# A change to a kernel

A Trainium2 kernel in Tile. Each change is traced through the code before it is run; then its result is given, and at the end why.

## The inputs

From the reference program:

~~~python
D_MODEL = 1024
BATCH = 1
SEQ = 256
DEPTH = 2
N_A_LAYERS = (DEPTH + 1) // 2
N_C_LAYERS = DEPTH // 2
D_FF = 4 * D_MODEL
EPS = 1e-6
NEG = -1e30
CONV_WIDTH = D_MODEL // 2
CONV_GROUPS = 8
CONV_K = 3
MLA_HEADS = 8
MLA_NOPE = 64
MLA_ROPE = 32
MLA_V = 64
MLA_KV_RANK = 256
MLA_Q_RANK = 3 * MLA_KV_RANK
ROPE_THETA = 10000.0
MLA_Q_BLOCK = 128
A_IN = 3 * CONV_WIDTH + MLA_Q_RANK + MLA_KV_RANK + MLA_ROPE
A_MIX = CONV_WIDTH + MLA_HEADS * MLA_V
NSA_HEADS = 16
NSA_GROUPS = 4
NSA_REP = NSA_HEADS // NSA_GROUPS
NSA_DH = 64
CMP_LEN = 32
CMP_STRIDE = 16
SLC_LEN = 64
N_SEL = 16
WINDOW = 512
NSA_Q_BLOCK = 32
FORCE_BONUS = 1e4
KV_W = NSA_GROUPS * NSA_DH
C_MIX = NSA_HEADS * NSA_DH
C_IN = C_MIX + 6 * KV_W + 3 * NSA_HEADS
kernel_name = "hybrid_shortconv_mla_nsa_trunk"
_drawn_inputs = setup_inputs
def setup_inputs(seed: int = 0) -> dict:
    key = jax.random.key(seed)
    ks = jax.random.split(key, 24)
    nA, nC, D = N_A_LAYERS, N_C_LAYERS, D_MODEL
    gain = lambda k, shape: 1.0 + _normal(k, shape, 0.05)
    return {
        "x": _normal(ks[0], (BATCH, SEQ, D), 1.0),
        "norm_mix_pre": gain(ks[1], (DEPTH, D)),
        "norm_mix_post": gain(ks[2], (DEPTH, D)),
        "norm_mlp_pre": gain(ks[3], (DEPTH, D)),
        "norm_mlp_post": gain(ks[4], (DEPTH, D)),
        "mlp_w1": _normal(ks[5], (DEPTH, D, D_FF), D ** -0.5),
        "mlp_w2": _normal(ks[6], (DEPTH, D_FF, D), D_FF ** -0.5),
        "a_w_in": _normal(ks[7], (nA, D, A_IN), D ** -0.5),
        "a_conv_w": _normal(ks[8], (nA, CONV_K, CONV_WIDTH), CONV_K ** -0.5),
        "a_q_norm": gain(ks[9], (nA, MLA_Q_RANK)),
        "a_w_q_up": _normal(ks[10], (nA, MLA_Q_RANK, MLA_HEADS * (MLA_NOPE + MLA_ROPE)), MLA_Q_RANK ** -0.5),
        "a_kv_norm": gain(ks[11], (nA, MLA_KV_RANK)),
        "a_w_kv_up": _normal(ks[12], (nA, MLA_KV_RANK, MLA_HEADS * (MLA_NOPE + MLA_V)), MLA_KV_RANK ** -0.5),
        "a_w_out": _normal(ks[13], (nA, A_MIX, D), A_MIX ** -0.5),
        "c_w_in": _normal(ks[14], (nC, D, C_IN), D ** -0.5),
        "c_cmp_pe_k": _normal(ks[15], (nC, CMP_LEN, NSA_DH), 0.1),
        "c_cmp_w1_k": _normal(ks[16], (nC, CMP_LEN, NSA_DH, NSA_DH), (CMP_LEN * NSA_DH) ** -0.5),
        "c_cmp_w2_k": _normal(ks[17], (nC, NSA_DH, NSA_DH), NSA_DH ** -0.5),
        "c_cmp_pe_v": _normal(ks[18], (nC, CMP_LEN, NSA_DH), 0.1),
        "c_cmp_w1_v": _normal(ks[19], (nC, CMP_LEN, NSA_DH, NSA_DH), (CMP_LEN * NSA_DH) ** -0.5),
        "c_cmp_w2_v": _normal(ks[20], (nC, NSA_DH, NSA_DH), NSA_DH ** -0.5),
        "c_w_out": _normal(ks[21], (nC, C_MIX, D), C_MIX ** -0.5),
    }
def setup_inputs(seed=0):
    import zlib
    import numpy as np
    out = dict(_drawn_inputs(seed))
    spreads = {}
    factors = {'a_q_norm': 7.798, 'a_kv_norm': 4.996, 'c_cmp_pe_k': 8.0}
    for name, (base, spread) in spreads.items():
        noise = np.random.default_rng([zlib.crc32(name.encode()), seed]).standard_normal(out[name].shape)
        drawn = base * np.exp(spread * noise) if base else spread * noise
        out[name] = __import__('jax').numpy.asarray(drawn.astype(out[name].dtype))
    for name, factor in factors.items():
        out[name] = (out[name] * factor).astype(out[name].dtype)
    return out
~~~

## The kernel

This version passes the check below. Parts that the changes do not touch are left out, as marked.

~~~python
import heapq
from contextlib import ExitStack
import numpy as np
import concourse.bass as bass
import concourse.tile as tile
from concourse import mybir
from concourse._compat import with_exitstack
F32 = mybir.dt.float32
F32R = mybir.dt.float32r
AF = mybir.ActivationFunctionType
OP = mybir.AluOpType
AX = mybir.AxisListType
PSUM = bass.MemoryType.PSUM
P = 128
S = 256
D = 1024
EPS = 1e-6
NEG = -1e30
BIG = 3e38
A_HEADS = 8
C_HEADS = 16
GRP = 4
REP = 4
DH = 64
NCMP = 15
WB = 5
class Trunk:
    def __init__(self, ctx, tc, A, out):
        self.tc, self.nc, self.A, self.out = tc, tc.nc, A, out
        self.cp = ctx.enter_context(tc.tile_pool(name="consts", bufs=1))
        self.mp = ctx.enter_context(tc.tile_pool(name="main", bufs=1))
        self.wp = ctx.enter_context(tc.tile_pool(name="weights", bufs=1))
        self.pa = ctx.enter_context(tc.tile_pool(name="acc", bufs=2, space=PSUM))
        self.pt = ctx.enter_context(tc.tile_pool(name="trp", bufs=2, space=PSUM))
        self.pool_no = 0
        self.clk, self.pend, self.seq, self.busy = 0.0, [], 0, False
    def tick(self, ns):
        self.clk += ns
        if self.busy:
            return
        while self.pend and self.pend[0][0] <= self.clk:
            self.pop()
    def pop(self):
        _, _, fn = heapq.heappop(self.pend)
        was, self.busy = self.busy, True
        fn()
        self.busy = was
    def defer(self, ns, fn):
        heapq.heappush(self.pend, (self.clk + ns, self.seq, fn))
        self.seq += 1
    def need(self, ready):
        while not ready():
            self.pop()
    def flush(self):
        while self.pend:
            self.pop()
    def mm(self, ps, a, b, start, stop, passes=1):
        self.nc.tensor.matmul(ps, a, b, start=start, stop=stop)
        n = 1
        for d in b.shape[1:]:
            n *= d
# ... lines 62 to 68 stand in the diff
        self.mm(ps, xh, wl, False, False)
        self.mm(ps, xl, wh, False, stop)
    def pool(self, name, **kw):
        self.pool_no += 1
        return self.tc.tile_pool(name=f"{name}{self.pool_no}", bufs=1, reuse_waits="tile", **kw)
    def small(self, w, tag, bufs=4):
        return self.mp.tile([P, w], F32, name=tag, tag=tag, bufs=bufs)
    def scratch(self, tag):
        return self.mp.tile([P, 512], F32, name=tag, tag=tag, bufs={"sq": 1, "pst": 2}[tag])
    def trp(self):
        return self.pt.tile([P, 4, P], F32, name="tr", tag="tr", bufs=2)
    def rstd_of(self, ms, eps, name):
# ... lines 81 to 83 left out
        if isinstance(ms, tuple):
            nc.vector.tensor_scalar(e, ms[0], ms[1], eps, OP.add, OP.add)
        else:
            nc.vector.tensor_scalar(e, ms, eps, None, OP.add)
        nc.gpsimd.tensor_tensor(r, e, self.mhalf, op=OP.pow)
        return r
    def chunk(self, ap, k, n, pool_hi=False):
        nc = self.nc
        raw = self.wp.tile([P, 1024], F32, name="raw", tag="raw", bufs=4)[:, :k * n]
        nc.sync.dma_start(raw, ap)
        hi = self.wp.tile([P, 1024], F32R, name="whi", tag="whi", bufs=WB)[:, :k * n]
# ... lines 95 to 97 left out
        else:
            nc.scalar.activation(hi, raw, AF.Copy)
        nc.vector.tensor_tensor(lo, raw, hi.bitcast(F32), op=OP.subtract)
# ... lines 101 to 103 left out
    def xslice(self, x, t, kt):
        self.need(lambda: x[t][kt // 4] is not None)
# ... lines 106 to 114 left out
    def group_steps(self, x, wname, j, nkt, n, epi, side, k=2, order=(0, 1), cs=None, major="t"):
        if cs is None:
# ... lines 117 to 131 left out
    def split_scaled(self, hi, lo, src, gcol):
        nc = self.nc
        nc.scalar.activation(hi, src, AF.Copy, scale=gcol)
        nc.vector.scalar_tensor_tensor(lo, src, gcol, hi.bitcast(F32), OP.mult, OP.subtract)
    def transposed(self, src, q, gcols, res, new=None):
# ... lines 137 to 139 left out
        for i in range(4):
            kt = 4 * q + i
            self.tr(ps[:, i, :], src[:, kt * P:(kt + 1) * P])
# ... lines 143 to 146 left out
    def xnorm(self, t):
        ms = self.small(2, "ms")
        for i in range(2):
            self.nc.scalar.activation(self.scratch("sq"), self.X[t][:, i * 512:(i + 1) * 512], AF.Square,
                                      scale=1.0 / 32.0, accum_out=ms[:, i:i + 1])
        return self.rstd_of((ms[:, 0:1], ms[:, 1:2]), EPS, "rx")
    def square_sum(self, ms, i, src):
        self.nc.scalar.activation(self.scratch("sq"), src, AF.Square, scale=1.0 / 32.0, accum_out=ms[:, i:i + 1])
    def finish(self, t, accs, ms, gp, idx, x, rx):
        nc = self.nc
        r = self.rstd_of((ms[:, 0:1], ms[:, 1:2]), EPS, "rp")
        for i in range(2):
            sl = slice(i * 512, (i + 1) * 512)
            tmp = self.scratch("pst")
            nc.vector.scalar_tensor_tensor(tmp, accs[i], r, gp[:, sl], OP.mult, OP.mult)
            nc.vector.tensor_tensor(self.X[t][:, sl], self.X[t][:, sl], tmp, op=OP.add)
            if idx == 4:
                nc.sync.dma_start(self.out[t * P:(t + 1) * P, sl], self.X[t][:, sl])
            else:
                self.defer(3600.0 + 1300.0 * i, lambda i=i: self.transposed(
                    self.X[t], i, self.cols[:, 8 * idx:8 * idx + 8], x[t]))
# ... lines 168 to 170 left out
        g = self.mp.tile([P, D], F32, name="gpost", tag="gpost", bufs=1)
        self.nc.sync.dma_start(g, self.A["gpost"][i:i + 1, :].to_broadcast([P, D]))
        return g
    def two_sided(self, x, wname, nkt, fin, k=2, tail=4, head=None):
# ... lines 175 to 177 left out
        if head is not None:
# ... lines 179 to 182 left out
        def steps(c, cg, t, w):
            if ps[cg][t] is None:
                ps[cg][t] = self.acc(cg)
            for i in range(k):
                kt = c * k + i
                self.kstep(ps[cg][t], x, t, kt, w, i, (cg, t) not in begun, kt == nkt - 1)
                begun.add((cg, t))
# ... lines 190 to 205 left out
    def mlp(self, layer, x, rx, fin):
        nc, A = self.nc, self.A
        with self.pool("hid") as hp:
            gp = self.gain_post(2 * layer + 1)
            hid = [[None] * 8 for _ in range(2)]
            def epi_for(j):
                def epi(t, ps):
                    r = hp.tile([P, 512], F32, name="hr", tag="hr", bufs=2)
                    nc.scalar.activation(r, ps, AF.Relu, scale=rx[t])
                    s = hp.tile([P, 512], F32, name="hs", tag="hs", bufs=3)
                    nc.vector.tensor_tensor(s, r, r, op=OP.mult)
                    def later():
                        pt = self.trp()
                        for i in range(4):
                            self.tr(pt[:, i, :], s[:, i * P:(i + 1) * P])
                        h = hp.tile([P, 4, P], F32R, name=f"hh{t}_{j}")
                        l = hp.tile([P, 4, P], F32R, name=f"hl{t}_{j}")
                        nc.scalar.activation(h, pt, AF.Copy)
                        nc.vector.tensor_tensor(l, pt, h.bitcast(F32), op=OP.subtract)
                        hid[t][j] = (h, l)
                    self.defer(3500.0, later)
# ... lines 227 to 229 left out
            self.two_sided(hid, f"w2_{layer}", 32, lambda t, accs, ms: fin(t, accs, ms, gp))
    def mixer_a(self, x, rx, fin):
        nc, A = self.nc, self.A
        with ExitStack() as st:
            lp = st.enter_context(self.pool("la"))
            pp = st.enter_context(self.pool("laps", space=PSUM))
            qs = [lp.tile([P, A_HEADS, 96], F32, name=f"qs{t}") for t in range(2)]
            ks = [lp.tile([P, A_HEADS, 96], F32, name=f"ks{t}") for t in range(2)]
            vs = [lp.tile([P, A_HEADS, 64], F32, name=f"vs{t}") for t in range(2)]
            krr = [lp.tile([P, 32], F32, name=f"krr{t}") for t in range(2)]
            kin = [lp.tile([P, 32], F32, name=f"kin{t}") for t in range(2)]
            gcs = [lp.tile([P, 512], F32, name=f"gcs{t}") for t in range(2)]
            gbs = [lp.tile([P, 512], F32, name=f"gbs{t}") for t in range(2)]
            rope_t = lp.tile([P, 2, 2, 16], F32, name="rope")
            mask = lp.tile([P, 256], F32, name="mask")
            uT = lp.tile([P, 4, 2 + S], F32, name="uT")
# ... lines 246 to 248 left out
            with self.pool("lc") as cpool:
# ... lines 250 to 255 left out
                def epi_a(t, ps):
                    nc.scalar.activation(cqs[t][:, 0:512], ps, AF.Copy, scale=rx[t])
                    nc.scalar.activation(self.scratch("sq"), cqs[t][:, 0:512], AF.Square,
                                         scale=(96.0 / 768.0) ** 0.5, accum_out=cms[t][:, 0:1])
                    self.defer(1500.0, lambda: self.transposed(cqs[t], 0, self.cols[:, 32:40], cT[t], ctile))
                def epi_b(t, ps):
                    nc.scalar.activation(cqs[t][:, 512:768], ps[:, 0:256], AF.Copy, scale=rx[t])
                    nc.scalar.activation(kin[t], ps[:, 256:288], AF.Copy, scale=rx[t])
                    nc.scalar.activation(self.scratch("sq")[:, :256], cqs[t][:, 512:768], AF.Square,
                                         scale=(96.0 / 768.0) ** 0.5, accum_out=cms[t][:, 1:2])
# ... lines 266 to 268 left out
                def epi_c(t, ps):
                    nc.scalar.activation(cqs[t][:, 768:1024], ps, AF.Copy, scale=rx[t])
                    nc.scalar.activation(self.scratch("sq")[:, :256], cqs[t][:, 768:1024], AF.Square,
                                         scale=1.0 / 16.0, accum_out=cms[t][:, 2:3])
                    self.defer(1500.0, lambda: self.transposed(cqs[t], 1, self.cols[:, 32:40], cT[t], ctile))
                    rkv[t] = self.rstd_of(cms[t][:, 2:3], EPS, "rkv")
                def epi_gc(t, ps):
                    nc.scalar.activation(gcs[t], ps, AF.Copy, scale=rx[t])
                cs = self.start(x)
                nc.sync.dma_start(rope_t, A["rope"])
                nc.sync.dma_start(mask, A["mask"])
# ... lines 280 to 283 left out
                qT = lp.tile([96, A_HEADS, S], F32, name="qT")
                kT = lp.tile([96, A_HEADS, S], F32, name="kT")
                ready = {}
                def heads_t(src, dst, j, t, name):
                    def fn():
                        pt = self.trp()
                        for i in range(4):
                            self.tr(pt[:96, i, :], src[t][:, 4 * j + i, :])
                        d = dst[:, 4 * j:4 * j + 4, t * P:(t + 1) * P]
                        if t == 0:
                            nc.scalar.activation(d, pt[:96], AF.Copy)
                        else:
                            nc.vector.tensor_copy(d, pt[:96])
                        ready[name, j, t] = True
                    return fn
                def epi_q(j):
                    def epi(t, ps):
                        q4 = qs[t][:, 4 * j:4 * j + 4, :]
                        p4 = ps.rearrange("p (h d) -> p h d", h=4)
                        qr = lp.tile([P, 128], F32, name="qr", tag="qr", bufs=2).rearrange("p (h d) -> p h d", h=4)
                        nc.scalar.activation(qr, p4[:, :, 64:96], AF.Copy, scale=rq[t])
                        nc.scalar.activation(q4[:, :, 0:64], p4[:, :, 0:64], AF.Copy, scale=rq[t])
                        self.rope(q4[:, :, 64:96], qr, rope_t[:, t], 4)
                        self.defer(3500.0, heads_t(qs, qT, j, t, "q"))
                    return epi
                def epi_k(t, ps):
                    nc.scalar.activation(ks[t][:, :, 0:64], ps.rearrange("p (h d) -> p h d", h=8), AF.Copy,
                                         scale=rkv[t])
                    for j in range(2):
                        self.defer(2500.0 + 1000.0 * j, heads_t(ks, kT, j, t, "k"))
                def epi_v(t, ps):
                    nc.vector.tensor_scalar(vs[t], ps.rearrange("p (h d) -> p h d", h=8), rkv[t], None, OP.mult)
                class Late:
                    def __init__(self, of, part):
                        self.of, self.part = of, part
                    def __getitem__(self, i):
                        p = self.of[1]
                        return None if p is None else (p[0][:, self.part], p[1][:, self.part])
# ... lines 322 to 324 left out
                self.group(cT, "a_qup", 0, 6, 384, epi_q(0), 0)
                self.group(cT, "a_qup", 1, 6, 384, epi_q(1), 1)
                self.group(ckv, "a_kv", 1, 2, 512, epi_v, 0)
            ap = st.enter_context(self.pool("lat"))
            self.ap = ap
            mixT = [[None, None], [None, None]]
            mla = [[ap.tile([P, 4, P], F32R, name=f"ml{c}{t}") for c in "hl"] for t in range(2)]
            yps = [None]
            def head_qk(h):
                pr = []
                for t in range(2):
                    self.need(lambda: ("q", h // 4, t) in ready and ("k", h // 4, t) in ready)
# ... lines 337 to 348 stand in the diff
                    pr.append(pb)
                self.defer(3400.0, lambda: head_t(h, pr))
            def head_t(h, pr):
                ptp = self.trp()
                self.tr(ptp[:, 0, :], pr[0])
                self.tr(ptp[:, 1, :], pr[1][:, 0:128])
                self.tr(ptp[:, 2, :], pr[1][:, 128:256])
                psb = ap.tile([P, 384], F32, name="psb", tag="psb", bufs=2)
                nc.vector.tensor_copy(psb.rearrange("p (a b) -> p a b", a=3), ptp[:, 0:3, :])
                self.defer(1200.0, lambda: head_pv(h, psb))
            def head_pv(h, psb):
                if h % 2 == 0:
                    yps[0] = pp.tile([P, 512], F32, name="yp", tag="yp", bufs=1)[:, :256]
                y = yps[0]
                o = y[64 * (h % 2):64 * (h % 2) + 64, :]
                self.mm(o, vs[0][:, h, :], psb[:, 0:256], True, False, 4)
                self.mm(o[:, 128:256], vs[1][:, h, :], psb[:, 256:384], False, True, 4)
                if h % 2 == 1:
                    for t in range(2):
                        mh, ml = mla[t]
                        nc.scalar.activation(mh[:, h // 2, :], y[:, t * P:(t + 1) * P], AF.Copy)
                        nc.vector.tensor_tensor(ml[:, h // 2, :], y[:, t * P:(t + 1) * P],
                                                mh[:, h // 2, :].bitcast(F32), op=OP.subtract)
# ... lines 372 to 374 left out
            for h in range(A_HEADS):
                self.defer(2500.0 + 3000.0 * h, lambda h=h: head_qk(h))
            self.group(x, "a_in", 1, 8, 512, epi_gc, 1)
            def epi_hv(t, ps):
                u = ap.tile([P, 512], F32, name="cu", tag="cu", bufs=2)
                nc.vector.scalar_tensor_tensor(u, ps, rx[t], gcs[t], OP.mult, OP.mult)
                def later():
                    pt = self.trp()
                    for i in range(4):
                        self.tr(pt[:, i, :], u[:, i * P:(i + 1) * P])
                    nc.scalar.activation(uT[:, :, 2 + t * P:2 + (t + 1) * P], pt, AF.Copy)
                self.defer(1500.0, later)
            self.group(x, "a_in", 2, 8, 512, epi_hv, 0)
            def epi_gb(t, ps):
                nc.scalar.activation(gbs[t], ps, AF.Copy, scale=rx[t])
                cv = ap.tile([P, 4, P], F32, name="cv", tag="cv", bufs=2)
                for i in range(4):
# ... lines 392 to 395 left out
                    nc.vector.scalar_tensor_tensor(a, u[1], w[:, 1:2], a, OP.mult, OP.add)
                    nc.vector.scalar_tensor_tensor(a, u[2], w[:, 2:3], a, OP.mult, OP.add)
                def later():
                    pt = self.trp()
                    mh = ap.tile([P, 4, P], F32R, name=f"mch{t}")
                    ml = ap.tile([P, 4, P], F32R, name=f"mcl{t}")
                    for i in range(4):
                        self.tr(pt[:, i, :], gbs[t][:, i * P:(i + 1) * P])
                    nc.vector.tensor_tensor(cv, pt, cv, op=OP.mult)
                    nc.scalar.activation(mh, cv, AF.Copy)
                    nc.vector.tensor_tensor(ml, cv, mh.bitcast(F32), op=OP.subtract)
                    mixT[t][1] = (mh, ml)
                self.defer(1500.0, later)
            self.group(x, "a_in", 3, 8, 512, epi_gb, 1)
            gp = self.gain_post(0)
            self.two_sided(mixT, "a_out", 8, lambda t, accs, ms: fin(t, accs, ms, gp))
    def rope(self, dst, src, tab, h):
# ... lines 413 to 416 left out
        x1, x2 = src[:, :, 0:16], src[:, :, 16:32]
        nc.gpsimd.tensor_tensor(a[:, :, 0:16], x2, sin, op=OP.mult)
        nc.gpsimd.tensor_tensor(a[:, :, 16:32], x1, sin, op=OP.mult)
        nc.vector.tensor_tensor(dst[:, :, 0:16], x1, cos, op=OP.mult)
        nc.vector.tensor_tensor(dst[:, :, 16:32], x2, cos, op=OP.mult)
        nc.vector.tensor_tensor(dst[:, :, 0:16], dst[:, :, 0:16], a[:, :, 0:16], op=OP.subtract)
        nc.vector.tensor_tensor(dst[:, :, 16:32], dst[:, :, 16:32], a[:, :, 16:32], op=OP.add)
    def compress_blocks(self, pool, pp, z, tok, t):
        nc = self.nc
        pt = self.trp()
        for g in range(GRP):
            self.tr(pt[:, g, :], tok[:, g, :])
        nc.scalar.activation(z[0:64, 0:4, t * P:(t + 1) * P], pt[0:64], AF.Copy)
        lo = max(t * P - 1, 0)
        nc.vector.tensor_copy(z[64:128, 0:4, lo:(t + 1) * P - 1], pt[64:128, :, 1 - t:])
    def compress(self, pool, pp, z, w1, name, hout):
        nc = self.nc
        ph = pp.tile([P, 512], F32, name="sc", tag="sc", bufs=2)
        for i in range(16):
            self.mm(ph[0:64, 0:75], w1[:, i, :], z[:, :, 2 * i:2 * i + 225:16], i == 0, i == 15, 4)
# ... lines 437 to 439 left out
        nc.vector.tensor_scalar(xx, ph[0:64, 0:60], b, None, OP.add)
        y = pool.tile([64, 60], F32, name=name + "y")
        nc.vector.tensor_tensor(y, xx, xx, op=OP.mult)
        nc.vector.tensor_scalar(y, y, 0.044715, 1.0, OP.mult, OP.add)
        nc.vector.tensor_tensor(y, y, xx, op=OP.mult)
        nc.scalar.activation(y, y, AF.Exp, scale=-2.0 * 0.7978845608028654)
        nc.vector.tensor_scalar(y, y, 1.0, None, OP.add)
        nc.vector.reciprocal(y, y)
        hout(xx.rearrange("p (g n) -> p g n", g=GRP), y.rearrange("p (g n) -> p g n", g=GRP))
    def mixer_c(self, x, rx, fin):
        nc, A = self.nc, self.A
        with ExitStack() as st:
            lp = st.enter_context(self.pool("ca"))
            pp = st.enter_context(self.pool("caps", space=PSUM))
            cbias = lp.tile([P, 2, C_HEADS, 16], F32, name="cbias")
            has = lp.tile([P, 2], F32, name="has")
            kTh = lp.tile([P, GRP, 2, 2, P], F32R, name="kTh")
            kTl = lp.tile([P, GRP, 2, 2, P], F32R, name="kTl")
            vh = [lp.tile([P, 4, 256], F32R, name=f"vh{t}") for t in range(2)]
# ... lines 459 to 468 stand in the diff
            gates = [lp.tile([P, 3, C_HEADS], F32, name=f"gates{t}") for t in range(2)]
            rq = [None, None]
            q1cs = []
            def rq_of(t):
                if rq[t] is None:
                    rq[t] = self.mp.tile([P, 1], F32, name=f"rq8{t}")
                    nc.vector.tensor_scalar(rq[t], rx[t], 0.125, None, OP.mult)
                return rq[t]
            with self.pool("cmp") as kp:
                tok = [kp.tile([P, 8, P], F32, name=f"tok{t}") for t in range(2)]
                w1 = [kp.tile([P, 16, 64], F32, name="cw1_" + n) for n in "kv"]
                z = [kp.tile([P, 5, S], F32, name="z_" + n) for n in "kv"]
                w2k = kp.tile([64, P], F32, name="w2k")
                w2v = kp.tile([64, 64], F32, name="w2v")
                hk = kp.tile([64, GRP, NCMP], F32, name="hk")
                hv = kp.tile([64, GRP, 3, 16], F32, name="hv")
                nc.gpsimd.memset(hv, 0.0)
                left = [0]
                def epi_c(t, ps):
                    src = ps.rearrange("p (b d) -> p b d", b=8)[:, :, None, :].to_broadcast([P, 8, 2, 64])
                    nc.scalar.activation(tok[t].rearrange("p b (c d) -> p b c d", c=2), src, AF.Copy, scale=rx[t])
                    for i in range(2):
                        def fn(i=i):
                            self.compress_blocks(kp, pp, z[i], tok[t][:, 4 * i:4 * i + 4, :], t)
                            if t == 1:
                                self.defer(1500.0, lambda: fold(i))
                        self.defer(2200.0 + 700.0 * i, fn)
                def fold(i):
                    if i == 0:
                        self.compress(kp, pp, z[0], w1[0], "ck", out_k)
                        self.defer(3500.0, last_k)
                    else:
                        self.compress(kp, pp, z[1], w1[1], "cv", out_v)
                        self.defer(3500.0, last_v)
                def out_k(xx, y):
                    nc.vector.tensor_tensor(hk, xx, y, op=OP.mult)
                def out_v(xx, y):
                    for c in range(3):
                        nc.vector.tensor_tensor(hv[:, :, c, 0:NCMP], xx, y, op=OP.mult)
                def last_k():
# ... lines 509 to 516 stand in the diff
                    for g in range(GRP):
                        self.mm(ph[0:48, g * 64:(g + 1) * 64], hv[:, g].rearrange("p c n -> p (c n)"), w2v,
                                True, True, 4)
                    for par in range(2):
                        dst = vcs.rearrange("p (a b) d -> p a b d", b=2)[:, :, par, 64 * par:64 * par + 64]
                        src = ph[0:48, 0:256].rearrange("p (a b d) -> p a b d", a=2, b=2)[:, :, par, :]
                        nc.scalar.activation(dst, src, AF.Copy)
                        nc.vector.tensor_tensor(dst[32:48], src[32:48], dst[32:48].bitcast(F32), op=OP.subtract)
                    left[0] += 1
                def epi_k(t, ps):
                    p8 = ps.rearrange("p (b d) -> p b d", b=8)
                    h = kp.tile([P, 8, 2, 64], F32R, name="kdh", tag="kdh", bufs=1)
                    l = kp.tile([P, 8, 2, 64], F32R, name="kdl", tag="kdl", bufs=1)
                    nc.scalar.activation(h, p8[:, :, None, :].to_broadcast([P, 8, 2, 64]), AF.Copy, scale=rx[t])
                    for c in range(2):
                        nc.vector.scalar_tensor_tensor(l[:, :, c, :], p8, rx[t], h[:, :, c, :].bitcast(F32),
                                                       OP.mult, OP.subtract)
# ... lines 534 to 540 stand in the diff
                            nc.vector.tensor_copy(dst[:, :, br, t, :], pt)
                        left[0] += 1
                    for i, (src, dst) in enumerate(((h, kTh), (l, kTl))):
                        for br in range(2):
                            self.defer(2200.0 + 1200.0 * i + 600.0 * br,
                                       lambda src=src, dst=dst, br=br: later(src, dst, br))
                def epi_v(br):
                    def epi(t, ps):
                        p4 = ps[:, 0:256].rearrange("p (a b d) -> p a b d", a=2, b=2)
                        h4 = vh[t][:, 2 * br:2 * br + 2].rearrange("p a (c d) -> p a c d", c=4)
                        l4 = vl[t][:, 2 * br:2 * br + 2].rearrange("p a (c d) -> p a c d", c=4)
                        nc.scalar.activation(h4[:, :, 0:4:3, :], p4, AF.Copy, scale=rx[t])
                        for b in range(2):
                            nc.vector.scalar_tensor_tensor(l4[:, :, 3 * b, :], p4[:, :, b, :], rx[t],
                                                           h4[:, :, 3 * b, :].bitcast(F32), OP.mult, OP.subtract)
                        if br == 0:
                            epi_g(t, ps[:, 256:304])
                    return epi
                def epi_g(t, ps):
                    e = kp.tile([P, 48], F32, name="ge", tag="ge", bufs=2)
                    nc.scalar.activation(e, ps, AF.Copy, scale=rx[t])
                    nc.scalar.activation(e, e, AF.Exp, scale=-1.0)
                    nc.vector.tensor_scalar(e, e, 1.0, None, OP.add)
                    g2 = gates[t].rearrange("p a b -> p (a b)")
# ... lines 565 to 573 left out
                nc.sync.dma_start(cbias, A["cbias"])
# ... lines 575 to 577 left out
                self.group(x, "c_v1", 0, 8, 256, epi_v(1), 1, k=4)
                self.need(lambda: left[0] == 10)
            qp = st.enter_context(self.pool("cq"))
            got = set()
            def epi_q(j):
                def epi(t, ps):
                    q8 = qp.tile([P, 8, P], F32R, name="q8", tag="q8", bufs=1)
                    p8 = ps.rearrange("p (h d) -> p h d", h=8)
                    r = rq_of(t)
                    nc.scalar.activation(q8[:, :, 0:64], p8, AF.Copy, scale=r)
                    nc.vector.scalar_tensor_tensor(q8[:, :, 64:128], p8, r, q8[:, :, 0:64].bitcast(F32),
                                                   OP.mult, OP.subtract)
# ... lines 590 to 596 stand in the diff
                        self.defer(1800.0 + 600.0 * i, lambda i=i: later(i))
                return epi
            self.group(x, "c_in", 2, 8, 512, epi_q(0), 0, order=(1, 0))
            q1 = self.group_steps(x, "c_in", 3, 8, 512, epi_q(1), 0, order=(1, 0))
            mixT = [[None, None], [None, None]]
            out_ps = {}
            def out_steps():
                cs = self.chunks("c_out", 0, range(2), 2, 512, True)
                for t in (1, 0):
                    out_ps[t] = self.acc(0)
                    for kt in range(4):
                        self.kstep(out_ps[t], mixT, t, kt, cs[kt // 2], kt % 2, kt == 0, False)
# ... lines 609 to 611 left out
            def fill(which, ns):
                if fills[which] is None:
                    return
                credit[0] += ns
                while credit[0] > 0:
                    try:
                        next(fills[which])
                    except StopIteration:
                        fills[which] = None
                        return
                    credit[0] -= 650.0
            heads = [(gp, g, t, r) for gp in range(2) for g in (2 * gp, 2 * gp + 1) for t in (1, 0)
                     for r in range(REP)]
            ptc, yps, biases, pts, pvq, waiting = {}, {}, {}, {}, [], []
            def head_qk(gp, g, t, r):
                self.need(lambda: (g, t) in got)
                if (g, "b") not in biases:
                    b = biases[g, "b"] = qp.tile([P, REP, 256], F32, name="bias", tag="bias", bufs=2)
                    nc.sync.dma_start(b, A["bias"][:, g])
                bias = biases[g, "b"]
                h, nk = 4 * g + r, (t + 1) * P
                nb = t + 1
                sp = pp.tile([P, 512], F32, name="sc", tag="sc", bufs=2)[:, :2 * nk]
# ... lines 635 to 648 stand in the diff
                for br in range(2):
                    sl = slice(br * nk, (br + 1) * nk)
                    nc.gpsimd.tensor_scalar(pb[:, sl], pb[:, sl], cf[:, br:br + 1], 1.0, OP.mult, OP.mult)
                return pb
            def head_t(gp, g, t, r, pb):
                n = 2 * (t + 1)
                if r == 0:
                    pts[g, t] = [qp.tile([P, n, 4, P], F32R, name=f"pt{c}{t}", tag=f"pt{c}{t}", bufs=1)
                                 for c in "hl"]
                ph, pl = pts[g, t]
                pt = self.trp()
                for b in range(n):
                    self.tr(pt[:, b, :], pb[:, b * P:(b + 1) * P])
                nc.scalar.activation(ph[:, :, r, :], pt[:, 0:n, :], AF.Copy)
                nc.vector.tensor_tensor(pl[:, :, r, :], pt[:, 0:n, :], ph[:, :, r, :].bitcast(F32), op=OP.subtract)
            def unit_pv(gp, g, t):
                par, nb = g % 2, t + 1
                ph, pl = pts[g, t]
                mms = []
                for b in range(2 * nb):
                    br, kb = b // nb, b % nb
                    vs = slice(par * P, (par + 1) * P)
                    sh, sl = vh[kb][:, br * 2 + gp, vs], vl[kb][:, br * 2 + gp, vs]
                    mh, ml = [q[:, b].rearrange("p a b -> p (a b)") for q in (ph, pl)]
                    mms += [(sh, mh), (sl, mh), (sh, ml)]
                mms.append((vcs[:, g, :], ("ptc", g, t)))
                for i, (a, b) in enumerate(mms):
                    pvq.append((gp, g, t, a, b, par == 0 and i == 0, par == 1 and i == len(mms) - 1))
            def pv(n):
                for _ in range(min(n, len(pvq))):
                    gp, g, t, a, b, first, last = pvq.pop(0)
                    if first:
                        yps[gp, t] = self.acc(1)
                    if isinstance(b, tuple):
                        self.need(lambda: (g, t) in ptc)
                        b = ptc[g, t]
                    self.mm(yps[gp, t], a, b, first, last)
                    if last:
                        mh, ml = self.xt_tile("h"), self.xt_tile("l")
                        m2 = mh.rearrange("p a b -> p (a b)")
                        y = yps[gp, t]
                        nc.scalar.activation(m2, y, AF.Copy)
# ... lines 691 to 699 stand in the diff
                    if g % 2 == 0 and t == 1 and r == 0:
                        if gp == 1:
                            while fills[0] is not None:
                                fill(0, 650.0)
# ... lines 704 to 738 stand in the diff
        nc.scalar.activation(s3, s3, AF.Exp)
        z = self.small(8, "csm")
        nc.vector.tensor_reduce(z, s3, AX.X, OP.add)
        nc.vector.reciprocal(z, z)
        nc.vector.tensor_tensor(z, z, gates[:, 0, 8 * gp:8 * gp + 8], op=OP.mult)
        nc.vector.tensor_tensor(s3, s3, z[:, :, None].to_broadcast([P, 8, 16]), op=OP.mult)
        pc = qp.tile([P, 8, 3, 16], F32R, name="cpc", tag="cpc", bufs=2)
        nc.scalar.activation(pc[:, :, 0:3:2, :], s3[:, :, None, :].to_broadcast([P, 8, 2, 16]), AF.Copy)
        nc.vector.tensor_tensor(pc[:, :, 1, :], s3, pc[:, :, 0, :].bitcast(F32), op=OP.subtract)
# ... lines 748 to 754 stand in the diff
        for i in range(2):
            self.defer(4500.0 + 1000.0 * i, lambda i=i: later(i))
    def start(self, x):
        nc, A = self.nc, self.A
        W = A["a_in"]
        cs = []
        with self.pool("init") as ip:
            raws = [ip.tile([P, 8, P], F32, name=f"x0{t}") for t in range(2)]
            def part(t, q):
                nc.sync.dma_start(raws[t][:, 4 * q:4 * q + 4, :], A["xT"][t, :, 4 * q:4 * q + 4, :])
                h, l = self.xt_tile("h"), self.xt_tile("l")
                for i in range(4):
                    kt = 4 * q + i
                    self.split_scaled(h[:, i, :], l[:, i, :], raws[t][:, kt, :], self.cols[:, kt:kt + 1])
                x[t][q] = (h, l)
            part(0, 0)
            cs.append(self.chunk(W[0, 0], 2, 512))
            part(1, 0)
            cs.append(self.chunk(W[0, 1], 2, 512))
            part(0, 1)
            part(1, 1)
            cs.append(self.chunk(W[0, 2], 2, 512))
            cs.append(self.chunk(W[0, 3], 2, 512))
        for t in range(2):
# ... lines 779 to 788 stand in the diff
        nc.sync.dma_start(self.cols, A["cols"])
        self.X = [self.mp.tile([P, D], F32, name=f"X{t}") for t in range(2)]
        x, rx = [[None, None], [None, None]], [None, None]
        self.rx0 = rx
        with self.tc.manual_schedule(engines={mybir.EngineType.PE}):
            for layer in range(2):
                for part in range(2):
                    idx = 2 * layer + part + 1
                    nx, nrx = [[None, None], [None, None]], [None, None]
                    def fin(t, accs, ms, gp, idx=idx, nx=nx, nrx=nrx):
                        self.finish(t, accs, ms, gp, idx, nx, nrx)
                    if part == 1:
                        self.mlp(layer, x, rx, fin)
                    elif layer == 0:
# ... lines 803 to 815 left out
def _pack(i):
# ... lines 817 to 827 left out
    a["ident"] = np.eye(P, dtype=f)
# ... lines 829 to 863 left out
    live = ki <= qi
    a["mask"] = np.where(live, 0.0, NEG).astype(f)
    slopes = (2.0 ** (-8.0 * np.arange(1, C_HEADS + 1) / C_HEADS)).astype(f)
    dist = (qi - ki).astype(f)
    bias = np.where(live[:, None, :], -(slopes[None, :, None] * dist[:, None, :]), f(NEG)).astype(f)
    a["bias"] = bias.reshape(P, GRP, REP, 256)
# ... lines 870 to 876 left out
    cb[:, :, NCMP] = 2.0 * NEG
    a["cbias"] = cb.reshape(2, P, C_HEADS, 16).transpose(1, 0, 2, 3)
# ... lines 879 to 894 left out
~~~

## The check

Each version is built for the chip and then run in the instruction-level simulator with its race detector on. The run must end, and the outputs must be finite and agree with the reference within bounds. A version can fail by a data race, a semaphore race, a deadlock, NaN or inf, wrong values, a read of memory that it has not written, or a refusal by the build. The simulator fills memory that was never written with NaN and refuses most reads of bytes that still belong to an earlier tile. Tile gives a tile its slot at its first write; tiles of one tag take their slots in the order in which the code first writes them, while other ready work may be reordered; a deadlock over slots is found when the kernel is built. The race detector takes semaphore waits and drains, with what follows from them, as order. Queue order serves between TensorE's matmuls and transposes, except in the row-tile case below; on another engine it does not order a compute instruction's write after an earlier compute instruction's read, whatever the distance. It also counts as data races, when nothing orders them, two engines on one PSUM bank and 32-partition quadrant, reads included; two matmuls from different row tiles of one tiling mode into one bank and quadrant; and two Pool instructions in which different Q7 cores both read or both write the same 16 partitions, the cores being counted from each operand's start partition. A wait on an engine's compute instruction covers its earlier compute instructions. Most reads of SBUF or PSUM bytes last written under another tensor's name are refused, padding included.

## Change 1, to the kernel above

~~~diff
--- before.py
+++ after.py
@@ -62,7 +62,10 @@
         self.tick(passes * max(25.0, n / 2.4 + 2.5))
     def tr(self, dst, src):
         self.nc.tensor.transpose(dst, src, self.ident)
-        self.tick(107.0)
+        self.tick(109.0)
+    def tr_r(self, dst, src):
+        self.nc.tensor.transpose(dst.bitcast(F32R), src, self.ident_r)
+        self.tick(56.0)
     def mm3(self, ps, x, w, start, stop):
         (xh, xl), (wh, wl) = x, w
         self.mm(ps, xh, wh, start, False)
@@ -337,12 +340,11 @@
                     nk = (t + 1) * P
                     sp = pp.tile([P, 512], F32, name="sc", tag="sc", bufs=1)[:, :nk]
                     self.mm(sp, qT[:, h, t * P:(t + 1) * P], kT[:, h, :nk], True, True, 4)
-                    ssb = ap.tile([P, 256], F32, name="ssb", tag="ssb", bufs=3)[:, :nk]
                     nm = self.small(1, "nm")
-                    nc.vector.tensor_tensor_reduce(ssb, sp, mask[:, 256 - nk:], -1.0, BIG, OP.add, OP.min, nm)
                     pb = ap.tile([P, 256], F32, name="pb", tag="pb", bufs=4)[:, :nk]
+                    nc.vector.tensor_tensor_reduce(pb, sp, mask[:, 256 - nk:], -1.0, BIG, OP.add, OP.min, nm)
                     sm = self.small(1, "sm")
-                    nc.scalar.activation(pb, ssb, AF.Exp, bias=nm, scale=-1.0, accum_out=sm)
+                    nc.scalar.activation(pb, pb, AF.Exp, bias=nm, scale=-1.0, accum_out=sm)
                     rs = self.small(1, "rs")
                     nc.vector.reciprocal(rs, sm)
                     nc.gpsimd.tensor_scalar(pb, pb, rs, 1.0, OP.mult, OP.mult)
@@ -459,10 +461,8 @@
             vl = [lp.tile([P, 4, 256], F32R, name=f"vl{t}") for t in range(2)]
             for v in vh + vl:
                 nc.gpsimd.memset(v[:, :, 64:192].bitcast(F32), 0.0)
-            kch = lp.tile([P, GRP, 16], F32R, name="kch")
-            kcl = lp.tile([P, GRP, 16], F32R, name="kcl")
-            nc.gpsimd.memset(kch.bitcast(F32), 0.0)
-            nc.gpsimd.memset(kcl.bitcast(F32), 0.0)
+            kc = lp.tile([P, GRP, 2, 16], F32R, name="kc")
+            nc.gpsimd.memset(kc.bitcast(F32), 0.0)
             vcs = lp.tile([48, GRP, P], F32R, name="vcs")
             nc.gpsimd.memset(vcs.bitcast(F32), 0.0)
             qT = [[lp.tile([P, 4, P], F32R, name=f"qT{t}{j}") for j in range(4)] for t in range(2)]
@@ -509,8 +509,9 @@
                     ph = pp.tile([P, 512], F32, name="sc", tag="sc", bufs=2)
                     self.mm(ph[:, 0:60], w2k, hk.rearrange("p g n -> p (g n)"), True, True, 4)
                     pk = ph[:, 0:60].rearrange("p (g n) -> p g n", g=GRP)
-                    nc.scalar.activation(kch[:, :, 0:NCMP], pk, AF.Copy)
-                    nc.vector.tensor_tensor(kcl[:, :, 0:NCMP], pk, kch[:, :, 0:NCMP].bitcast(F32), op=OP.subtract)
+                    nc.scalar.activation(kc[:, :, 0, 0:NCMP], pk, AF.Copy)
+                    nc.vector.tensor_tensor(kc[:, :, 1, 0:NCMP], pk, kc[:, :, 0, 0:NCMP].bitcast(F32),
+                                            op=OP.subtract)
                     left[0] += 1
                 def last_v():
                     ph = pp.tile([P, 512], F32, name="sc", tag="sc", bufs=2)
@@ -534,7 +535,7 @@
                     def later(src, dst, br):
                         pt = self.trp()
                         for g in range(GRP):
-                            self.tr(pt[:, g, :], src[:, br * 4 + g].rearrange("p c d -> p (c d)").bitcast(F32))
+                            self.tr_r(pt[:, g, :], src[:, br * 4 + g].rearrange("p c d -> p (c d)"))
                         if br == 0:
                             nc.scalar.activation(dst[:, :, br, t, :], pt, AF.Copy)
                         else:
@@ -590,7 +591,7 @@
                     def later(i):
                         pt = self.trp()
                         for r in range(4):
-                            self.tr(pt[:, r, :], q8[:, 4 * i + r, :].bitcast(F32))
+                            self.tr_r(pt[:, r, :], q8[:, 4 * i + r, :])
                         nc.scalar.activation(qT[t][2 * j + i], pt, AF.Copy)
                         got.add((2 * j + i, t))
                     for i in range(2):
@@ -635,14 +636,13 @@
                 for i, k in enumerate((kTh, kTl)):
                     self.mm(sp, qT[t][g][:, r, :], k[:, g, :, 0:nb, :].rearrange("p a b c -> p a (b c)"),
                             i == 0, i == 1)
-                pb = qp.tile([P, 512], F32, name="pbn", tag="pbn", bufs=4)
-                ssb = qp.tile([P, 512], F32, name="ssb", tag="ssb", bufs=2)
+                pb = qp.tile([P, 2 * nk], F32, name=f"pbn{t}", tag=f"pbn{t}", bufs=4)
                 nm, sm, cf = self.small(2, "nm2"), self.small(2, "sm2"), self.small(2, "cf2")
                 for br in range(2):
                     sl = slice(br * nk, (br + 1) * nk)
-                    nc.vector.tensor_tensor_reduce(ssb[:, sl], sp[:, sl], bias[:, r, 256 - nk:], -1.0, BIG,
+                    nc.vector.tensor_tensor_reduce(pb[:, sl], sp[:, sl], bias[:, r, 256 - nk:], -1.0, BIG,
                                                    OP.add, OP.min, nm[:, br:br + 1])
-                    nc.scalar.activation(pb[:, sl], ssb[:, sl], AF.Exp, bias=nm[:, br:br + 1], scale=-1.0,
+                    nc.scalar.activation(pb[:, sl], pb[:, sl], AF.Exp, bias=nm[:, br:br + 1], scale=-1.0,
                                          accum_out=sm[:, br:br + 1])
                 nc.vector.reciprocal(sm, sm)
                 nc.vector.tensor_tensor(cf, gates[t][:, 1:3, h], sm, op=OP.mult)
@@ -691,9 +691,9 @@
                         nc.vector.tensor_tensor(ml.rearrange("p a b -> p (a b)"), y, m2.bitcast(F32),
                                                 op=OP.subtract)
                         mixT[t][gp] = (mh, ml)
-            LAG = 3
+            LAG = 5
             seq = heads + [None] * (LAG + 4)
-            prob = {}
+            prob, late = {}, []
             for i, hd in enumerate(seq):
                 if hd is not None:
                     gp, g, t, r = hd
@@ -704,35 +704,37 @@
                             credit[0] = 0.0
                         for tt in (1, 0):
                             self.need(lambda: (2 * gp, tt) in got and (2 * gp + 1, tt) in got)
-                            self.cmp_scores(qp, pp, qT[tt], kch, kcl, cbias[:, tt], gates[tt], gp, tt, ptc)
+                            self.cmp_scores(qp, pp, qT[tt], kc, cbias[:, tt], gates[tt], gp, tt, ptc)
                     prob[i] = head_qk(*hd)
+                pv(4 if hd is not None else 8)
+                if i < 16:
+                    fill(0, 900.0 if i < 12 else 0.0)
+                elif i >= 24:
+                    fill(1, 450.0)
+                while late:
+                    unit_pv(*late.pop())
                 j = i - LAG
                 if 0 <= j < len(heads):
                     head_t(*heads[j], prob.pop(j))
                     if heads[j][3] == REP - 1:
-                        unit_pv(*heads[j][:3])
-                pv(4 if hd is not None else 8)
-                if i < 16:
-                    fill(0, 900.0 if i < 12 else 0.0)
-                elif i >= 22:
-                    fill(1, 400.0)
+                        late.append(heads[j][:3])
+            while late:
+                unit_pv(*late.pop())
             pv(len(pvq))
             while fills[1] is not None:
                 fill(1, 650.0)
             gp_ = self.gain_post(2)
             self.two_sided(mixT, "c_out", 8, lambda t, accs, ms: fin(t, accs, ms, gp_),
                            head=([out_ps[0], out_ps[1]], 2))
-    def cmp_scores(self, qp, pp, qT, kch, kcl, cbias, gates, gp, t, ptc):
+    def cmp_scores(self, qp, pp, qT, kc, cbias, gates, gp, t, ptc):
         nc = self.nc
         sp = pp.tile([P, 512], F32, name="sc", tag="sc", bufs=2)
         for h in range(8):
             g, r = 2 * gp + h // 4, h % 4
-            o = sp[:, h * 16:(h + 1) * 16]
-            self.mm(o, qT[g][:, r, :], kch[:, g, :], True, False, 2)
-            self.mm(o, qT[g][:, r, :], kcl[:, g, :], False, True, 2)
+            self.mm(sp[:, h * 32:(h + 1) * 32], qT[g][:, r, :], kc[:, g].rearrange("p c n -> p (c n)"), True, True, 4)
         s3 = qp.tile([P, 8, 16], F32, name="cs3", tag="cs3", bufs=2)
-        nc.vector.tensor_tensor(s3, sp[:, 0:128].rearrange("p (h n) -> p h n", h=8), cbias[:, 8 * gp:8 * gp + 8, :],
-                                op=OP.add)
+        nc.vector.tensor_reduce(s3, sp[:, 0:256].rearrange("p (h c n) -> p h n c", h=8, c=2), AX.X, OP.add)
+        nc.vector.tensor_tensor(s3, s3, cbias[:, 8 * gp:8 * gp + 8, :], op=OP.add)
         m = self.small(8, "cmx")
         nc.vector.tensor_reduce(m, s3, AX.X, OP.max)
         nc.vector.tensor_tensor(s3, s3, m[:, :, None].to_broadcast([P, 8, 16]), op=OP.subtract)
@@ -748,7 +750,7 @@
         def later(i):
             pt = self.trp()
             for r in range(4):
-                self.tr(pt[0:48, r, :], pc[:, 4 * i + r].rearrange("p c n -> p (c n)").bitcast(F32))
+                self.tr_r(pt[0:48, r, :], pc[:, 4 * i + r].rearrange("p c n -> p (c n)"))
             o = qp.tile([48, 512], F32R, name="ptc", tag="ptc", bufs=4)
             nc.scalar.activation(o.rearrange("p (a b) -> p a b", a=4), pt[0:48], AF.Copy)
             ptc[2 * gp + i, t] = o
@@ -779,10 +781,12 @@
             nc.sync.dma_start(self.X[t], A["x"][t * P:(t + 1) * P, :])
             self.rx0[t] = self.xnorm(t)
         nc.sync.dma_start(self.ident, A["ident"])
+        nc.scalar.activation(self.ident_r, self.ident, AF.Copy)
         return cs
     def run(self):
         nc, A = self.nc, self.A
         self.ident = self.cp.tile([P, P], F32, name="ident")
+        self.ident_r = self.cp.tile([P, P], F32R, name="ident_r")
         self.cols = self.cp.tile([P, 52], F32, name="cols")
         self.mhalf = self.cp.tile([P, 1], F32, name="mhalf")
         nc.vector.memset(self.mhalf, -0.5)
~~~

### Trace

1. Hunks in order.
 - `tr` tick becomes 109; `tr_r` is added (F32R transpose, tick 56).
 - Mixer A: `ssb` is dropped, `pb` is used in place.
 - `kch`/`kcl` become one `kc` [P,4,2,16]; `last_k` writes its two halves.
 - The k, q and `pc` transposes use `tr_r`.
 - Mixer C `head_qk`: `ssb` is dropped, tags are `pbn0`/`pbn1`, 4 slots each.
 - `LAG` goes 3 to 5, `late` delays `unit_pv`, `pv` moves before `head_t`, and `fill(1)` starts at i=24.
 - `cmp_scores`: one matmul per head into 32 columns, then a reduce.
 - `ident_r` is allocated and written.

2. `tr_r`: are the operands legal and written? `ident_r` is written by `nc.scalar.activation(self.ident_r, self.ident, AF.Copy)` in `start`, before mixer C traces any `tr_r`. The sources `h`, `l`, `q8` and `pc` are F32R tiles. The output is a 4-byte bitcast of `pt`, the same tensor and width. The Trainium skill's PSUM page says that transposes write the input dtype uncast, which matches. This closes.

3. In-place `pb` in mixer A: VectorE writes `pb` from `sp`, ScalarE exponentiates it onto itself at equal addresses, Pool scales it. Each step depends on the previous one through the same tile. With four slots, the new first writer waits for the transposes of the old tile. The removed `ssb` carried no other wait.

4. `kc`: the memset covers both halves, column 15 included. `last_k` writes `[:, :, 0, 0:15]` and `[:, :, 1, 0:15]`. `left[0] == 10` still counts it.

5. `cmp_scores` values: head h fills columns 32h to 32h+31, h=7 ending at 255. Every matmul has start and stop True. A start clears bits and not data (Trainium skill, PSUM page), so earlier heads' columns survive. The view `p h n c` reduced on X adds hi and lo parts; column 15 gives 0 plus the large negative `cbias`. Values agree.

6. `pbn{t}` slots under `LAG = 5`: before `head_t(i-5)`, heads i-5 to i are live, six in all. The t pattern is 1111 0000, so at most four share a t. Head 8 reuses head 0's slot, transposed at i=5. Bytes: 4*2048 + 4*1024 = 12288, equal to the old 6*2048. `ident_r` adds 512 bytes. This closes.

7. `pt{c}{t}`, one slot: does the delay of `unit_pv` let a new unit overwrite an unread one? `head_t(3)` is at i=8, `unit_pv(0,0,1)` at i=9 after `pv`. It queues 4*3+1 = 13 matmuls, drained at i=10, 11, 12 (12 of them) and i=13 (the last). `head_t(8)`, r=0, comes later in i=13. For t=0: 7 matmuls queued at i=13, drained at i=14 and 15, next `head_t(12)` at i=17. Order holds.

8. `ptc`, `bufs=4`: four tiles per gp, and gp=1's come from deferred `later` calls started at i=16. When are gp=0's last read? The `ptc` matmul is the last of each unit. Unit (g=1,t=1): `head_t(11)` at i=16, `unit_pv` at i=17, pv 4+4+4 at i=18 to 20, its 13th matmul at i=21. Unit (g=1,t=0): `head_t(15)` at i=20, `unit_pv` at i=21, the 7th matmul at i=23. The g=0 tiles are last read at i=13 and i=15.

9. When do the gp=1 calls pop? Each `cmp_scores` ticks 8*4*25 = 800 ns. Let 0 be the clock after the second one. The t=1 calls are due at 3700 and 4700 (A0, A1), the t=0 calls at 4500 and 5500 (B0, B1). Any pop by the `need` between them only brings A0 and A1 earlier.
 - i=16: `head_qk` 2*215.8 = 432, `pvq` empty, `head_t(11)` 436: 868.
 - i=17: 432, pv empty, `head_t(12)` 218: 1517.
 - i=18: 432, pv 863, 218: 3030.
 - i=19: 432 gives 3462; the second pv matmul gives 3894, A0 pops (+224); the fourth gives 4549, B0 pops (+224), 4773, so A1 pops too (+224), 4997; `head_t(14)` gives 5215.
 - i=20: head 20 is t=0, 218 gives 5434; the first pv matmul gives 5650, B1 pops. Three more matmuls follow, then `head_t(15)`.

10. Who can hold which slots there? A0 and B0 take the two slots freed by the g=0 tiles. A1 transposes into a `tr` tile, then its ScalarE copy writes a new `ptc`, which needs a slot of (1,1) or (1,0). Neither is free: their matmuls are at i=21 and i=23. So A1's `tr` tile stays held. `head_t(14)` passes through the other slot. B1 transposes into that slot, and its copy is blocked likewise. `trp` has `bufs=2`, so both are now held.

11. `head_t(15)` at i=20 calls `self.trp()` and must write a third `tr` tile on TensorE. TensorE is under `manual_schedule`, so its order is the code's. The matmul that would release (1,1) stands at i=21, after `head_t(15)`. Cycle: `head_t(15)` waits for a `tr` slot, that waits for A1's copy, that waits for a `ptc` slot, that waits for a matmul behind `head_t(15)`. No reordering of ScalarE work helps.

12. Does the same clock trap the old code? With LAG 3, (1,1)'s last matmul is at i=17, near 2400 ns, well before A1. (1,0)'s last is in i=19's `pv`. B1 pops in i=19's `head_qk`, near 5600, just before it. Only one `tr` slot is held, `head_t(16)` uses the other, and the matmul is reached. The later reads of the new order are what make the second slot stick. The margin is wide: B1 is due at 5500, while `head_t(15)` starts near 6500.

13. Weighing: data, shapes and `pt`/`pbn` slots close. The `ptc` and `tr` slots form a cycle on a fixed TensorE order, to be found when the kernel is built. The remaining doubt is the left-out fill lines, which could only shift the clock somewhat. A deadlock is forecast.

Verdict before the run: it deadlocks (chance of passing: 9 in 100).

### Result

The version deadlocked.

~~~text
DeadlockException: Deadlock detected!
Tile gpost_4969 (needed by I-4970, InstDMACopy from kernel.py::175) is waiting for a slot of tag 'gpost' (without tag= or offset=, a tile's tag is its name) of pool 'main' (bufs=1); all of that tag's slots are held by gpost_4773.
Tile whi_4821 (needed by I-4823, InstActivation from kernel.py::102) is waiting for a slot of tag 'whi' (without tag= or offset=, a tile's tag is its name) of pool 'weights' (bufs=5); all of that tag's slots are held by whi_4501, whi_4507, whi_4777, whi_4797, whi_4815.
Tile raw_4977 (needed by I-4978, InstDMACopy from kernel.py::96) is waiting for a slot of tag 'raw' (without tag= or offset=, a tile's tag is its name) of pool 'weights' (bufs=4); all of that tag's slots are held by raw_4819, raw_4825, raw_4831, raw_4971.
Tile ptc_4360 (needed by I-4361, InstActivation from kernel.py::755) is waiting for a slot of tag 'ptc' (without tag= or offset=, a tile's tag is its name) of pool 'cq10' (bufs=4); all of that tag's slots are held by ptc_3828, ptc_3847, ptc_4344, ptc_4353.
Tile tr_4393 (needed by I-4394, InstMatmult from kernel.py::64) is waiting for a slot of tag 'tr' (without tag= or offset=, a tile's tag is its name) of pool 'trp' (bufs=2); all of that tag's slots are held by tr_4355, tr_4383.
If the tiles on a line above must be live at the same time, raise bufs= for their tag or give some of them another tag.
  line 895, in kernel: with tile.TileContext(nc) as tc:
~~~

## Trying a fix

Steps 10 and 11 found it: `ptc_4360` is A1's copy, behind `ptc_3828` and `ptc_3847`; `tr_4355` is A1's, `tr_4383` B1's, `tr_4393` that of `head_t(15)`. A repair must put a `ptc` reader earlier in TensorE order; reading `ptc` first in each unit needs no space.

~~~diff
--- before.py
+++ after.py
@@ -665,5 +665,5 @@
                 par, nb = g % 2, t + 1
                 ph, pl = pts[g, t]
-                mms = []
+                mms = [(vcs[:, g, :], ("ptc", g, t))]
                 for b in range(2 * nb):
                     br, kb = b // nb, b % nb
@@ -672,5 +672,4 @@
                     mh, ml = [q[:, b].rearrange("p a b -> p (a b)") for q in (ph, pl)]
                     mms += [(sh, mh), (sl, mh), (sh, ml)]
-                mms.append((vcs[:, g, :], ("ptc", g, t)))
                 for i, (a, b) in enumerate(mms):
                     pvq.append((gp, g, t, a, b, par == 0 and i == 0, par == 1 and i == len(mms) - 1))
~~~

The (1,1) `ptc` read moves to the first matmul at i=18, before A1 pops at i=19, so A0, B0 and A1 all get slots. Only B1 holds a `tr` tile, until the (1,0) read at i=22; `head_t` passes through the other. The start matmul now has 48 rows but still writes all 128 partitions and 512 columns. Flags and counts stay. The left-out clock lines and the changed summation order are small risks; a fault hidden behind this one is the larger. Chance of passing: 84 in 100.

The patched version passed the check.

The run confirms that moving the `ptc` read forward cures the deadlock and keeps `LAG = 5`; the patched version was not run on a chip. Each unit gives up slack: its other matmuls now stand behind the one that waits for ScalarE's `ptc` copy. "A repair must put a `ptc` reader earlier" is too strong: with the readers left in place, issuing the producers later also breaks the cycle.

## Why change 1 failed

The rule is that producers waiting for slots must not together hold every slot that a fixed TensorE order needs before it reaches the releasing read. It comes from the message and from `manual_schedule`. Before the change, `LAG = 3` and the immediate `unit_pv` put the last g=1 reads at i=17 and i=19, so at most one `tr` tile was stuck.

On a chip. The build stops while the instructions are being ordered, so no program exists and nothing reaches a chip.

The trace in hindsight. Steps 8 to 11 decided it. Recounting gives the same order: 13 and 7 matmuls per unit, last reads at i=21 and i=23, and the fourth call after the first `pv` matmul of i=20. Step 12's count for the old order also holds: (1,1) ends near 2371 ns, and the fourth call pops near 5600.

In the patched version the same units read `ptc` at i=18 and i=22. The third call then finds a slot and only the fourth waits, which leaves one `tr` slot for `head_t`.

Step 13's remark on the left-out fill lines is a guess. The result settles that they did not prevent the cycle; `fill` is not called with time to spend from i=16 through i=23, apart from draining `fills[0]` before `cmp_scores`.

To carry over. When a software-pipeline lag grows, recount the last read of every slotted tile against producers issued by a separate clock such as `defer`. Check whether producers that are stuck can together hold every slot of a tag that the fixed-order engine needs before it reaches the releasing read.
